# A change to a kernel

A Trainium2 kernel in raw Bass. Each change is traced through the code before it is run; then its result is given, and at the end why.

## The inputs

From the reference program:

~~~python
D_MODEL = 1024
BATCH = 1
SEQ = 256
DEPTH = 2
N_META = 16
D_ATTN = 512
D_REC = 512
D_MIX = D_ATTN + D_REC
ATTN_HEADS = 4
ATTN_HEAD_DIM = 64
V_HEAD_DIM = 2 * ATTN_HEAD_DIM
ROPE_DIM = ATTN_HEAD_DIM // 4
ROPE_THETA = 500000.0
REC_BLOCKS = 8
REC_BLOCK_DIM = D_REC // REC_BLOCKS
CONV_WIDTH = 4
LRU_C = 8.0
D_FF = -(-8 * D_MODEL // (3 * 256)) * 256
Q_BLOCK = 128
EPS = 1e-6
N_IN = 3 * D_ATTN + 2 * D_REC
GRID_W = 64
CTX_LEN = 256
NEG_INF = -1e30
MIX_WIDTH = D_MODEL
A_GROUPS = 4
A_CHUNK = 128
A_WIDTH = MIX_WIDTH // 2
A_GDIM = A_WIDTH // A_GROUPS
B_HEADS = 8
B_WIDTH = MIX_WIDTH - A_WIDTH
B_HDIM = B_WIDTH // B_HEADS
NA_ROWS = 8
NA_COLS = 16
NA_QCB = NA_COLS
NA_KCB = 2 * NA_COLS
C_HEADS = 16
C_KV_HEADS = 4
C_HDIM = D_MODEL // C_HEADS
C_QBLOCK = 128
ROPE_THETA_2 = 10000.0
D_FF_2 = 2816
CONV_W = 3
N_EVEN = (DEPTH + 1) // 2
N_ODD = DEPTH // 2
IN_AB = 2 * A_WIDTH + 3 * B_WIDTH
IN_C = (C_HEADS + 2 * C_KV_HEADS) * C_HDIM
_drawn_inputs = setup_inputs
def setup_inputs(seed=0):
    out = dict(first_inputs(seed))
    for name, value in second_inputs(seed + 1).items():
        if name != "x":
            out[name + "_2"] = value
    return out
def setup_inputs(seed=0):
    import zlib
    import numpy as np
    out = dict(_drawn_inputs(seed))
    spreads = {}
    factors = {'q_norm_g': 5.636,
     'k_norm_g': 4.985,
     'lambda_q2': 4.035,
     'subln_g': 3.866,
     'b_rg': 8.0,
     'b_ig': 8.0,
     'rec_norm_g': 3.589,
     'norm_ffn_g': 3.559,
     'a_b_s_2': 46.448,
     'a_v_g_2': 64.0,
     'b_rpb_2': 64.0,
     'c_q_g_2': 64.0,
     'c_k_g_2': 64.0,
     'conv_b_2': 52.867,
     'ctx_2': 3.201,
     'c_ctx_2': 3.305,
     'b_ada_2': 8.0,
     'norm_g_2': 6.278}
    for name, (base, spread) in spreads.items():
        noise = np.random.default_rng([zlib.crc32(name.encode()), seed]).standard_normal(out[name].shape)
        drawn = base * np.exp(spread * noise) if base else spread * noise
        out[name] = __import__('jax').numpy.asarray(drawn.astype(out[name].dtype))
    for name, factor in factors.items():
        out[name] = (out[name] * factor).astype(out[name].dtype)
    return out
~~~

## The kernel

This version passes the check below. Parts that the changes do not touch are left out, as marked.

~~~python
import math
from contextlib import ExitStack
import numpy as np
import concourse.bass as bass
from concourse import mybir
F32 = mybir.dt.float32
F32R = mybir.dt.float32r
ACT = mybir.ActivationFunctionType
ALU = mybir.AluOpType
AX_X = mybir.AxisListType.X
P = 128
D = 1024
# ... lines 13 to 44 left out
def rope_tables_second():
    t = np.arange(SEQ)
    inv = (np.float32(10000.0) ** (-np.arange(16, dtype=np.float32) / np.float32(16))).astype(np.float32)
    rows = (t // 64).astype(np.float32)[:, None] * inv
    cols = (t % 64).astype(np.float32)[:, None] * inv
    ang = np.concatenate([rows, cols], axis=-1).astype(np.float32)
# ... lines 51 to 60 left out
    both = np.concatenate([ident, ones, bones, spread], 1)
# ... lines 62 to 97 left out
def program(nc, hT, ctxT, params, lamv, wgate, wsb, rpb, c_both, c_first, c_second,
            w_in1, w_out1, w_gu1, w_dn1, w_ada, w_in2, w_out2, w_qkv, w_outc, w_up2, w_dn2, out):
    ctx = ExitStack()
    with ctx:
# ... lines 102 to 104 left out
        def S(name):
            if name not in sems:
                sems[name] = ctx.enter_context(nc.semaphore(name))
            return sems[name]
# ... lines 109 to 132 left out
        PB = ctx.enter_context(nc.psum_tensor("PB", [P, 4, 512], F32))
# ... lines 134 to 136 left out
        XH, XL = tiles(XH_t, 0, KD, 512), tiles(XL_t, 0, KD, 512)
# ... lines 138 to 172 left out
        class Linear:
# ... lines 174 to 224 left out
            def freed(self, i, s):
# ... lines 226 to 231 left out
                for t in range((self.n - self.lag) * self.tps, self.n * self.tps):
# ... lines 233 to 237 left out
                    if t == s * self.tps:
                        rows = []
                    if t >= s * self.tps:
                        rows.append(now)
                    if t == s * self.tps + self.tps - 1:
                        return rows
# ... lines 244 to 251 left out
        XV = (XH, XL)
# ... lines 253 to 274 left out
        class Norm:
# ... lines 276 to 295 left out
            def value(self, name, k, v=0):
                return {"n_sq": self.q0 + k + 1, "n_acc": self.a0 + k,
                        "n_xn": self.xn[v] + k + 1 if v < len(self.xn) else 0, "n_hi": self.h0 + v * KD + k + 1,
                        "x_ready": self.xr0 + v * KD + k + 1, "post": self.p0 + v * KD // 2 + k + 1}[name]
        class Joint:
# ... lines 301 to 325 left out
            def high(self, v, p):
                return "j_x", self.x0 + 8 * v + 2 * p + 1
# ... lines 328 to 345 left out
        def tiles_ready(n, v=None):
            v = len(n.groups) - 1 if v is None else v
            return lambda k: ("x_ready", n.value("x_ready", k, v))
# ... lines 349 to 385 left out
        for l in range(2):
            both = [(0, SEQ, (l, 0, A_MIX), (0, 0)), (SEQ, T2, (l, 1, A_MIX), (0, 1))]
            T = T2 if l == 0 else SEQ
            if l == 0:
# ... lines 390 to 401 left out
                mixed = lambda k: ("g_ready", k + 1) if k < 4 else ("a_low", 2 * (k - 3))
            else:
# ... lines 404 to 413 left out
                mixed = lambda k: ("a_low", 8 + k + 1)
            w = linear("copy", w_out2 if l == 0 else w_outc, 4, T, XV, mixed, dst=YV)
            plan.append(("linear", w))
            w.after = ("a_low", 8)
# ... lines 418 to 459 left out
        conv = [[tmp[:, F0 + (2 * j + x) * 512:F0 + (2 * j + x + 1) * 512] for x in range(2)] for j in range(2)]
        def tapv(l, t):
            return pcol(("fcw", l), t * 2 * FT, 2 * FT)
        def biasv(l):
            return pcol(("fcb", l), 0, 2 * FT)
        def av(l, v, n0, n):
            return tiles(ada, l * 96, 48, 2)[:, n0:n0 + n, v]
        def shiftc(l, shift, k):
            return av(l, shift[1], shift[0] + k, 1)
        GR = 4 * T1
        XR, GA, QQ, KK = (prj1[:, 4 * j:4 * j + 4, :] for j in range(4))
        def sp1(j):
            return tiles(big, FH * 512 + j * GR, 4, T1)
        XC, IG, AA = (tiles(Y, j * GR, 4, T1) for j in range(3))
        XCH, XCL = tiles(AL_t, 0, 4, T1), tiles(AL_t, GR, 4, T1)
        XCHf = tiles(AL_t.bitcast(F32), 0, 4, T1)
        RG, TT = XR, sp1(1)
        def o_bank(h):
            return PB[:, (0, 2, 1, 0)[h], :]
        ada_psum = ((PB[:, 3, 0:256], PB[:, 3, 256:512]), (PB[:, 1, 0:256], PB[:, 2, 0:256]))
        wg_raw = big[:, FH * 512 + 2 * GR:FH * 512 + 2 * GR + 1024]
        wgh_t, wgl_t = (AL_t[:, 2 * GR + j * 1024:2 * GR + (j + 1) * 1024] for j in (1, 2))
        wgh_f = AL_t.bitcast(F32)[:, 2 * GR + 1024:2 * GR + 2048]
        SQ1 = [sp1(3), sp1(3)]
        TA, TB = [sp1(0), sp1(1)], sp1(2)
        OB = sp1(0)
        m1_V = tiles(tmp, 0, 3, 512)
        m1_AT = [tmp[:, 1536 + j * 384:1536 + (j + 1) * 384] for j in range(2)]
        m1_P = [tiles(tmp, 2304 + j * 2 * T1, 2, T1) for j in range(2)]
        m1_A = [tmp[:, 2304 + 4 * T1 + j * T1:2304 + 4 * T1 + (j + 1) * T1] for j in range(2)]
        m1_row = [tmp[:, 2304 + 6 * T1 + j * T1:2304 + 6 * T1 + (j + 1) * T1] for j in range(2)]
        lr_row = Y[:, 3 * GR:3 * GR + T1]
        TQ = T1 // 4
        lr_q = m1_row[1][:, TQ:2 * TQ]
        c1c = cphase[:, 0:T1].unsqueeze(1)
        c1s = cphase[:, T1:2 * T1].unsqueeze(1)
        M0 = 2 * T1
        tail_mask = cphase[:, M0:M0 + T1]
        tri = cphase[:, M0 + T1:M0 + T1 + P]
        rot1 = cphase[:, M0 + T1 + P:M0 + T1 + 2 * P]
        band = [cphase[:, M0 + T1 + 2 * P + 56 * x:M0 + T1 + 2 * P + 56 * (x + 1)] for x in range(2)]
        rotg = [cphase[:, M0 + T1 + (2 + g) * P + 112:M0 + T1 + (3 + g) * P + 112] for g in range(2)]
        c2c = cphase[:, 0:SEQ].unsqueeze(1)
        c2s = cphase[:, SEQ:2 * SEQ].unsqueeze(1)
        window = cphase[:, 512:768].unsqueeze(1)
        rot2 = cphase[:, 768:896]
        mirror = cphase[:, 896:1024]
        wsT = tiles(cphase, 1024, 4, 128)
        bsb = cphase[:, 1024 + 512:1024 + 1024]
        a_V = tiles(tmp, 0, 4, 512)
        a_P = [[tmp[:, 2048 + (2 * j + c) * 512:2048 + (2 * j + c + 1) * 512] for c in range(2)] for j in range(3)]
# ... lines 511 to 516 stand in the diff
        m3_V = tiles(tmp, 0, 4, 256)
        rotg2 = [cphase[:, 1024 + g * P:1024 + (g + 1) * P] for g in range(2)]
        M3 = ((prj2[:, 8:10, :], 2, T2), (prj2[:, 0:4, 0:SEQ], 4, SEQ), (prj2[:, 4:8, 0:SEQ], 4, SEQ))
        turn_of = (2, 0, 1)
        m3_SQ = [tiles(big, 6144 + n * 1024, M3[n][1], M3[n][2]) for n in range(3)]
        m3_at = [1024 + (1, 2, 0)[n] * 1024 for n in range(3)]
        m3_TA = [tiles(tmp, m3_at[n], M3[n][1], M3[n][2]) for n in range(3)]
        m3_TB = [tiles(tmp, 4096, M3[n][1], SEQ) for n in range(3)]
        m3_row = [prj2[:, n, SEQ:T2] for n in range(3)]
        m3_RH = [AL_t[:, 4352 + n * SEQ:4352 + (n + 1) * SEQ] for n in range(3)]
        m3_RL = [AL_t[:, 3584 + n * SEQ:3584 + (n + 1) * SEQ] for n in range(3)]
        m3_RHf = [AL_t.bitcast(F32)[:, 4352 + n * SEQ:4352 + (n + 1) * SEQ] for n in range(3)]
        def quarters(b):
            return PB[:, b:b + 2, :].rearrange("p b (n t) -> p (b n) t", t=SEQ)
        m3_rot = [quarters(2), quarters(2), quarters(2)]
        m3_sums = [PB[:, b, 0:SEQ] for b in (3, 1, 1)]
        m3_bc = PB[:, 0:2, :].rearrange("p b (n t) -> p n b t", t=SEQ)
        raw_loaded = [S(f"raw_loaded{i}") for i in range(RAW)]
        raw_done = [S(f"raw_done{i}") for i in range(RAW)]
        def repeat(eng, n, step, body, loop=True):
            groups = n // step if loop else 0
            if groups >= 2:
                with eng.Fori(0, groups) as i:
                    for s in range(step):
                        body(i, s)
            else:
                groups = 0
            for s in range(groups * step, n):
                body(0, s)
        def first(i, s, n):
            return isinstance(i, int) and s < n
        head = lins[0].head()
        qkv_done = [x.a0 + x.n * x.outs for x in lins if x.lru and x.lru[1] == 4]
        block = ctx.enter_context(nc.Block())
        @block.sync
        def _(sp):
            for k in range(0, KD, 2):
                sp.dma_start(H1[:, k:k + 2, :], hT[k * P:(k + 2) * P].rearrange("(k p) t -> p k t", p=P)).then_inc(
                    S(f"hT_loaded{k // 2}"), 16)
            sp.dma_start(cboth[:, :], c_both[:, 0:384]).then_inc(S("cboth_loaded"), 16)
            sp.dma_start(tmp[:, 4480:4608], c_both[:, 384:512]).then_inc(S("spread_loaded"), 16)
            sp.dma_start(par[:, 0:8], params[:, 0:8]).then_inc(S("gain_loaded"), 16)
            nf = c_first.shape[1]
            def ada_load(slot, r):
                b, q = divmod(slot, 4)
                if r >= RAW:
                    sp.wait_ge(raw_done[r % RAW], 2 * (r // RAW))
                src = w_ada[8 * b + q // 2:8 * b + 8:2, :, q % 2 * 512:q % 2 * 512 + 512]
                sp.dma_start(RAWV[:, r % RAW, :].rearrange("p (g n) -> p g n", g=4),
                             src.rearrange("g p n -> p g n")).then_inc(raw_loaded[r % RAW], 16)
            def load(i, s, L):
# ... lines 568 to 602 left out
        def _(pe):
# ... lines 604 to 631 left out
            def out_early(L, o):
# ... lines 633 to 635 left out
                for k in L.early:
                    c = w + k * P
                    for m, (W, X) in enumerate(((WH_t, XH), (WH_t, XL), (WL_t, XH))):
                        pe.matmul(PA[:, (L.b0 + o) % 4, 0:L.T], W[:, c:c + P], X[:, k, L.x0:L.x0 + L.T],
                                  start=(k == L.early[0] and m == 0), stop=False)
            def linear_pe(L):
# ... lines 642 to 647 left out
                def body(i, s):
# ... lines 649 to 652 left out
                    for oo in range(L.outs):
# ... lines 654 to 656 left out
                        if first(i, o, 4):
                            if L.prev and not L.loop and not L.early:
                                name, value = L.prev.evacuated(L.prev.n * L.prev.outs - 4 + o)
                                pe.wait_ge(S(name), value)
# ... lines 661 to 669 left out
                        for n, k in enumerate(L.order):
                            if s == 0 and oo == 0:
                                name, value = L.ready(k)
                                pe.wait_ge(S(name), value)
# ... lines 674 to 697 left out
            def second_down(L):
                hi, lo = L.rhs
                w, bank = L.place(1, 0), (L.b0 + 1) % 4
                name, value = L.prev.evacuated(L.prev.n * L.prev.outs - 3)
                pe.wait_ge(S(name), value)
# ... lines 703 to 712 left out
            def four_tiles(L):
                hi, lo = L.rhs
                weights = [(L.place(s, oo), L.b0 + 2 * s + oo, s, oo) for s in range(2) for oo in range(2)]
                for o in range(4 if L.prev else 0):
                    name, value = L.prev.evacuated(L.prev.n * L.prev.outs - 4 + o)
                    pe.wait_ge(S(name), value)
                for v, (a, b, ready) in enumerate(L.parts):
# ... lines 720 to 727 left out
                    for k in range(0, KD, n):
                        if L.lead:
                            name, value = L.lead.high(v, k // 2)
                            pe.wait_ge(S(name), value)
                            step(k, hi)
                            step(k + 1, hi)
                        name, value = ready(k)
                        pe.wait_ge(S(name), value)
# ... lines 736 to 781 left out
            def norm_pe(n):
                norm_slots_pe(n, "start")
                pe.wait_ge(S("n_acc"), n.value("n_acc", KD - 1 - n.own))
# ... lines 785 to 787 left out
                for k in range(KD - 1 - n.own, KD):
                    x = acc if k == KD - 1 - n.own else own_squares(n, k)
                    if x is not acc:
                        pe.wait_ge(S("n_sq"), n.value("n_sq", k))
# ... lines 792 to 805 left out
                if n.writer:
                    name, value = n.writer.evacuated(n.writer.n * n.writer.outs - 1)
                    pe.wait_ge(S(name), value)
                for j in range(4):
                    r = slice(32 * j, 32 * j + 32)
# ... lines 811 to 817 left out
            def lru_gates(l, half):
# ... lines 819 to 827 left out
                for i in (2 * half, 2 * half + 1):
                    for g in range(2):
                        w = slice((g * 4 + i) * P, (g * 4 + i + 1) * P)
# ... lines 831 to 842 left out
            def spread_quarters(g):
                for i in range(4):
                    for j in range(4):
                        for c in range(2):
                            r, x = slice(32 * j, 32 * j + 32), 32 * j + 8 * i + 4 * c
# ... lines 848 to 885 left out
            def mix1_pe(l):
# ... lines 887 to 909 left out
                def scores(u):
                    if u >= 2:
                        pe.wait_ge(S("at_m"), 9 * l + u - 1)
                    for c in range(2):
                        r = slice(64 * c, 64 * c + 64)
# ... lines 915 to 925 left out
                def turn(u):
# ... lines 927 to 932 left out
                    for kb in range(qb + 1 if u else 3):
                        n = min(128, T1 - 128 * kb)
                        c = 128 * (qb + kb) if u else 128 * kb
                        mm = pe.transpose(PB[0:n, e % 2, c:c + 128], m1_A[u % 2][:, 128 * kb:128 * kb + n], ident)
                    mm.then_inc(S("at_T"), 1)
                def values(e, heads=range(4)):
# ... lines 939 to 944 left out
                    for v in [e - 1] if e else heads:
                        for kb in range(2 if e else 3):
                            n = min(128, T1 - 128 * kb)
                            if e:
                                o = PB[:, 2, 128 * kb:256]
                                x = at[0:n, 0:256] if kb == 0 else at[:, 256:384]
                            else:
                                o = PB[:, 2, 16 * v:16 * v + 16]
                                x = at[0:n, 128 * kb + TAIL * v + 16:128 * kb + TAIL * v + 32]
                            mm = pe.matmul(o, m1_V[0:n, kb, v * 128:(v + 1) * 128], x, start=(kb == 0),
                                           stop=(kb == (1 if e else 2)), skip_group_check=True)
                    if e or 3 in heads:
                        mm.then_inc(S("at_o"), 1)
                scores(0)
                scores(1)
                turn_values(2)
                ada_sums(A.first + 1, A.raw0 + 1)
                for u in range(9):
                    if u == 8:
                        values(3)
                    if u + 2 < 9:
                        scores(u + 2)
                    turn(u)
                    if u in (2, 3):
                        values(0, range(2 * u - 4, 2 * u - 2))
                    elif u in (4, 6):
                        values(u // 2 - 1)
                    if u == 3:
                        ada_turn()
                    if u in (0, 1, 4, 5, 6, 7):
                        n = 2 + u - 2 * (u >= 4)
                        ada_sums(A.first + n, A.raw0 + n)
                values(4)
                pe.wait_ge(S("at_m"), 9 * l + 9)
                pe.wait_ge(S("x_ready"), out.ready(4)[1])
                out_early(out, 0)
                ada_turn()
                pe.wait_ge(S("o_sq"), 2 * l + 1)
                row_sums(PB[:, 1, :], TB, (0, 1), banded(1))
                out_early(out, 1)
                pe.wait_ge(S("o_sq"), 2 * l + 2)
                row_sums(PB[:, 1, :], TB, (2, 3), banded(1)).then_inc(S("o_sum"), 1)
                out_early(out, 2)
                ada_sums(B.first, B.raw0)
                out_early(out, 3)
                pe.wait_ge(S("o_rc"), l + 1)
                for h in range(4):
                    if h == 3:
                        pe.wait_ge(S("o_n"), 4 * l + 1)
                    spread_rows(o_bank(h), m1_row[0][:, 0:TQ], h).then_inc(S("o_bc"), 1)
                ada_sums(B.first + 1, B.raw0 + 1)
            def attend_pe(second, n, scores, keys, value, beside):
                P0 = 16 * second
# ... lines 998 to 1007 stand in the diff
                    pe.wait_ge(S("a_ev"), 2 * P0 + 4 * v + 4)
                    if v >= 2:
                        pe.wait_ge(S("a_low"), P0 // 2 + v - 1)
# ... lines 1011 to 1017 stand in the diff
                for t in range(n + 4):
                    if t < n:
                        scores(t)
                    if 2 <= t < n + 2:
                        turn(t - 2)
                    beside(t)
                    if t >= 4 and t % 2 == 0:
                        values((t - 4) // 2)
            def gmlp_pe(L, o):
                if o == 1:
                    pe.wait_ge(S("g_v"), 1)
                    for i in range(4):
                        mm = pe.matmul(PB[:, 2, :], ones, prj2[:, 4 + i, :], start=(i == 0), stop=(i == 3))
                    mm.then_inc(S("g_sum"), 1)
                elif o == 2:
                    for i in range(4):
                        pe.wait_ge(S("g_sq"), i + 1)
                        mm = pe.matmul(PB[:, 3, :], ones, g_sq[:, i, :], start=(i == 0), stop=(i == 3))
                    mm.then_inc(S("g_sum"), 1)
                elif o == 4:
                    pe.wait_ge(S("g_n"), 4)
                    for n in range(4):
                        for g in range(4):
                            mm = pe.transpose(PB[:, n, g * 128:(g + 1) * 128],
                                              prj2[:, 4 + g, n * 128:(n + 1) * 128], ident)
                        mm.then_inc(S("g_T"), 1)
                elif o == 5:
                    pe.wait_ge(S("csecond_loaded"), 32)
                    pe.wait_ge(S("g_ev"), 4)
                    for g in range(4):
                        for n in range(4):
                            mm = pe.matmul(PB[:, g, n * 128:(n + 1) * 128], g_V[:, n, g * 128:(g + 1) * 128],
                                           wsT[:, g, :], start=True, stop=True)
                        mm.then_inc(S("g_m"), 1)
                elif o == 7:
                    pe.wait_ge(S("of_act"), L.a0)
                    pe.wait_ge(S("g_b"), 4)
                    for n in range(4):
                        for i in range(4):
                            mm = pe.transpose(PB[:, n, i * 128:(i + 1) * 128], prj2[:, 16 + i, n * 128:(n + 1) * 128],
                                              ident)
                        mm.then_inc(S("v2_T"), 1)
            def mix2_pe(before):
                pe.wait_ge(S("of_act"), before.a0 + before.n * before.outs)
                pe.wait_ge(S("v2_ev"), 4)
                pe.wait_ge(S("q2_ready"), 1)
                pe.wait_ge(S("bias_ready"), 1)
                def keys(p):
                    return range(4) if p % 4 < 2 else range(2, 4)
                def scores(p):
                    i, b = divmod(p, 4)
# ... lines 1069 to 1071 left out
                    for c in range(2):
                        r = slice(64 * c, 64 * c + 64)
# ... lines 1074 to 1082 left out
                attend_pe(0, 16, scores, keys,
                          lambda v, c, kb: a_V[:, kb, (v // 2 * 2 + c) * 64:(v // 2 * 2 + c) * 64 + 64], lambda t: None)
# ... lines 1085 to 1094 left out
            def spread_heads(n):
                pe.wait_ge(S("m3_rows"), turn_of[n] + 1)
                for j in range(4):
                    r = slice(32 * j, 32 * j + 32)
# ... lines 1099 to 1142 left out
            def mix3_pe(before):
# ... lines 1144 to 1150 left out
                def scores(p):
# ... lines 1152 to 1156 left out
                    for c in range(2):
                        r = slice(64 * c, 64 * c + 64)
# ... lines 1159 to 1161 left out
                def value(v, c, kb):
                    g = v // 4 * 2 + c
                    return m3_V[:, kb, g * 64:(g + 1) * 64]
                attend_pe(1, 16, scores, lambda p: range(4), value, last_values)
# ... lines 1166 to 1184 left out
        def _(dve):
# ... lines 1186 to 1196 left out
            def accumulate(n, k):
                if k == 0 or k >= KD - n.own:
                    return
                dve.wait_ge(S("n_sq"), n.value("n_sq", k))
                if k > 1:
                    dve.wait_ge(S("n_acc"), n.value("n_acc", k - 1))
# ... lines 1203 to 1212 left out
            def tail_product(J, k):
                name, value = J.yg(k)
                dve.wait_ge(S(name), value)
# ... lines 1216 to 1329 left out
            def norm_dve(n):
# ... lines 1331 to 1343 left out
                def scale(v, k):
                    a, b, gain, _ = n.groups[v]
                    if k >= 4:
                        dve.wait_ge(S("x_ready"), n.value("x_ready", k - 4, v))
# ... lines 1348 to 1350 left out
                def low(v, k):
                    a, b, _, shift = n.groups[v]
                    dve.wait_ge(S("n_hi"), n.value("n_hi", k, v))
                    if shift is None:
                        ins = dve.tensor_tensor(XL[:, k, a:b], scaled(a, b, k), XHf[:, k, a:b], ALU.subtract)
                    else:
                        ins = dve.scalar_tensor_tensor(XL[:, k, a:b], scaled(a, b, k), shiftc(n.l, shift, k),
# ... lines 1358 to 1371 left out
            def joint_dve(J):
# ... lines 1373 to 1393 left out
                def low(g):
                    v, p = divmod(g, 4)
                    dve.wait_ge(S("j_x"), J.x0 + 2 * g + 2)
                    k, c = slice(2 * p, 2 * p + 2), slice(SEQ * v, SEQ * v + SEQ)
                    dve.tensor_tensor(XL[:, k, c], j_xf[g % 2], XHf[:, k, c], ALU.subtract).then_inc(S("x_ready"), 1)
# ... lines 1399 to 1430 left out
            def update_dve(n, v):
                a, b, gain, _ = n.groups[v]
                for p in range(KD // 2 + 1):
                    if p < KD // 2:
                        if p >= 2:
                            dve.wait_ge(S("post"), n.value("post", p - 2, v))
# ... lines 1437 to 1439 left out
                    if p:
                        k = 2 * p - 2
                        dve.wait_ge(S("n_xn"), n.value("n_xn", k + 1, v))
# ... lines 1443 to 1501 left out
            def lru_dve(l, stage):
# ... lines 1503 to 1537 left out
                elif stage == 12:
                    dve.wait_ge(S("lr_hi"), l + 1)
                    dve.tensor_tensor(XL[:, 4:8, 0:T1], IG, XHf[:, 4:8, 0:T1], ALU.subtract).then_inc(S("x_ready"), 1)
# ... lines 1541 to 1573 left out
            def mix1_dve(l):
# ... lines 1575 to 1625 left out
                def o_low(h):
                    dve.wait_ge(S("o_hi"), 4 * l + h + 1)
                    dve.tensor_tensor(XL[:, h, 0:T1], OB[:, h, :], XHf[:, h, 0:T1], ALU.subtract).then_inc(S("x_ready"), 1)
# ... lines 1629 to 1636 left out
                VA, UU = prj2[:, 4:8, :], prj2[:, 0:4, :]
                if o == 1:
                    dve.wait_ge(S("g_sum"), 1)
                    link(dve.tensor_scalar(g_mu, PB[:, 2, :], 1.0 / 512, None, ALU.mult))
                    for i in range(4):
                        dve.tensor_tensor(VA[:, i, :], VA[:, i, :], g_mu, ALU.subtract).then_inc(S("g_vc"), 1)
                elif o == 2:
                    dve.wait_ge(S("g_rt"), 1)
                    link(dve.reciprocal(g_rt, g_rt))
                    for i in range(4):
                        dve.scalar_tensor_tensor(VA[:, i, :], VA[:, i, :], pcol("avg", i), g_rt, ALU.mult,
                                                 ALU.mult).then_inc(S("g_n"), 1)
                elif o == 5:
                    dve.wait_ge(S("csecond_loaded"), 32)
                    dve.wait_ge(S("g_u"), 1)
                    for g in range(4):
                        dve.wait_ge(S("g_m"), g + 1)
                        b = bsb[:, g * 128:(g + 1) * 128].unsqueeze(1).to_broadcast([P, 4, 128])
                        dve.tensor_tensor(VA[:, g, :].rearrange("p (n t) -> p n t", t=128),
                                          PB[:, g, :].rearrange("p (n t) -> p n t", t=128), b,
                                          ALU.add).then_inc(S("g_b"), 1)
                    for g in range(4):
                        dve.wait_ge(S("g_b"), g + 1)
                        dve.tensor_tensor(VA[:, g, :], VA[:, g, :], UU[:, g, :], ALU.mult).then_inc(S("g_y"), 1)
                elif o == 8:
                    dve.wait_ge(S("rpb_loaded"), 16 * 32)
                    dve.tensor_tensor(tiles(Y, 0, 16, 256), tiles(Y, 0, 16, 256),
                                      window.to_broadcast([P, 16, 256]), ALU.add).then_inc(S("bias_ready"), 1)
            def mix2_dve():
                def gmlp_low(t):
                    if 2 <= t < 6:
                        g = t - 2
                        dve.wait_ge(S("g_hi"), g + 1)
                        dve.tensor_tensor(XL[:, g, :], prj2[:, 4 + g, :], XHf[:, g, :],
                                          ALU.subtract).then_inc(S("g_ready"), 1)
                attend("a2", 0, 16, lambda p: 512 if p % 4 < 2 else 256, lambda v: (v // 2 + 4, v % 2 * 256), gmlp_low)
            def attend(name, P0, n, width, place, beside):
                def negmax(p):
                    dve.wait_ge(S(name + "_s"), p + 1)
                    for c in range(2):
                        if p >= 3:
                            dve.wait_ge(S(name + "_e"), 2 * p + c - 5)
                        dve.tensor_reduce(a_m[p % 3][:, c:c + 1], PA[:, 2 * (p % 2) + c, 0:width(p)], AX_X, ALU.max,
                                          negate=True).then_inc(S(name + "_m"), 1)
                def norm(p):
                    dve.wait_ge(S(name + "_e"), 2 * p + 2)
                    w = width(p)
                    link(dve.reciprocal(a_r[p % 3], a_s[p % 3]))
                    for c in range(2):
                        dve.tensor_scalar(a_P[p % 3][c][:, 0:w], a_P[p % 3][c][:, 0:w], a_r[p % 3][:, c:c + 1], None,
                                          ALU.mult).then_inc(S("a_p"), 1)
# ... lines 1688 to 1694 stand in the diff
                        negmax(t)
                    if 1 <= t <= n:
                        norm(t - 1)
                    if t >= 6 and t % 2 == 0:
                        lowv((t - 6) // 2)
                    beside(t)
                lowv(n // 2 - 1)
            def rope_straight(n):
                src, nt, w = M3[n]
                gain = cqg8 if n else pcol("ckg")
                last = dve.scalar_tensor_tensor(m3_TA[n][:, :, 0:SEQ], src[:, :, 0:SEQ], gain,
                                                c2c.to_broadcast([P, nt, SEQ]), ALU.mult, ALU.mult)
                if w > SEQ:
                    last = dve.tensor_scalar(m3_TA[n][:, :, SEQ:w], src[:, :, SEQ:w], gain, None, ALU.mult)
                link(last)
            def rope_turned(n):
                dve.wait_ge(S("m3_rot"), turn_of[n] + 1)
                dve.tensor_tensor(m3_TB[n], m3_rot[n][:, 0:M3[n][1], :], c2s.to_broadcast([P, M3[n][1], SEQ]),
                                  ALU.mult).then_inc(S("m3_t2"), 1)
            def rope_sum(n):
                dve.wait_ge(S("m3_t2"), turn_of[n] + 1)
                link(dve.tensor_tensor(m3_TA[n][:, :, 0:SEQ], m3_TA[n][:, :, 0:SEQ], m3_TB[n], ALU.add))
            def head_recip(n):
                dve.wait_ge(S("m3_rt"), turn_of[n] + 1)
                dve.reciprocal(m3_row[n], m3_row[n]).then_inc(S("m3_rc"), 1)
            def head_low(n):
                dve.wait_ge(S("m3_rh"), turn_of[n] + 1)
                dve.tensor_tensor(m3_RL[n], m3_row[n], m3_RHf[n], ALU.subtract).then_inc(S("m3_rows"), 1)
            def head_scale(n):
                dve.wait_ge(S("m3_bc"), 2 * turn_of[n] + 2)
                dst = M3[n][0] if n else tiles(big, 8 * 512, 4, SEQ)
                dve.tensor_tensor(dst.rearrange("p (n b) t -> p n b t", b=2),
                                  tiles(tmp, m3_at[n], 4, SEQ).rearrange("p (n b) t -> p n b t", b=2), m3_bc,
                                  ALU.mult).then_inc(S("m3_ready"), 1)
            def heads_dve(L, o):
                if o == 1:
                    dve.wait_ge(S("of_act"), L.a0)
                    dve.wait_ge(S(L.scaled[0]), L.scaled[1])
                    rope_straight(1)
                elif o == 2:
                    rope_turned(1)
                    rope_sum(1)
                    head_recip(1)
                elif o == 3:
                    head_low(1)
                    head_scale(1)
                elif o == 4:
                    dve.wait_ge(S("of_act"), L.a0)
                    rope_straight(2)
                    rope_turned(2)
                    rope_sum(2)
                    head_recip(2)
                elif o == 5:
                    head_low(2)
                    dve.wait_ge(S("of_act"), L.a0 + 2)
                    rope_straight(0)
                elif o == 6:
                    head_scale(2)
                    head_recip(0)
                    rope_turned(0)
                    head_low(0)
# ... lines 1756 to 1780 left out
        def _(act):
# ... lines 1782 to 1786 left out
            def split_hi(L, i, s, q):
# ... lines 1788 to 1790 left out
                act.activation(WH_t[:, w:w + L.cols], RAWV[:, r % RAW, part * UNIT:part * UNIT + L.cols],
                               ACT.Copy).then_inc(S("w_hi"), 1)
            unturned = []
            def ada_columns():
                while unturned:
                    b = unturned.pop()
                    act.wait_ge(S("ada_col"), b + 1)
                    act.activation(adag[:, 4 * b:4 * b + 4, :].rearrange("p j (t v) -> p j t v", v=2),
                                   ada_psum[b // 6][1].rearrange("p (t j r) -> p j t r", t=2, r=32)[:, :, :, 0:2],
                                   ACT.Copy).then_inc(S("ada_free"), 1)
            def ada_sums(slot, r):
# ... lines 1802 to 1804 left out
                if q == 3:
                    act.wait_ge(raw_done[r % RAW], 2 * (r // RAW) + 2)
                    act.activation(ada_rows(b), ada_psum[b // 6][0], ACT.Copy).then_inc(S("ada_row"), 1)
                    unturned.append(b)
            def square(n, k, src):
# ... lines 1810 to 1815 left out
                else:
                    if k >= 3:
                        act.wait_ge(S("n_acc"), n.value("n_acc", k - 2))
                    dst = sqb[k % 2]
                act.activation(dst[:, 0:n.T], src, ACT.Square).then_inc(S("n_sq"), 1)
            def tail_gain(J, k, ps):
# ... lines 1822 to 1829 left out
                name, value = J.yg(k)
                for v, a, gain, _, _ in J.halves:
                    y = YV[:, k, a:a + SEQ]
                    ins = act.activation(y, ps[:, a:a + SEQ] if J.copy else y, ACT.Copy, scale=modc(*gain, k))
                ins.then_inc(S(name), 1)
                act.wait_ge(S(name), value)
# ... lines 1836 to 1844 left out
            def linear_act(L):
# ... lines 1846 to 1848 left out
                def hidden_high(i, s, prod):
                    act.activation(AH[:, s + i * st, 0:T], prod, ACT.Copy).then_inc(S("hid_hi"), 1)
                def body(i, s):
# ... lines 1852 to 1859 left out
                    if L.kind in ("copy", "add"):
                        for q in range(L.outs):
# ... lines 1862 to 1874 left out
                            if L.kind == "copy":
                                o = L.outs * s + q
                                k = (0 if L.kt == FH else L.tile0) + o + i * (L.outs * st)
                                act.activation(L.dst[:, k, 0:T], PA[:, (L.b0 + o) % 4, 0:T], ACT.Copy).then_inc(S("of_act"), 1)
# ... lines 1879 to 1944 left out
            def joint_act(J):
# ... lines 1946 to 1956 left out
                for v, a, _, gain, shift in J.halves:
                    for p in range(4):
                        act.wait_ge(S("j_hn"), J.f0 + 4 * v + p + 1)
                        x = j_hn[p % 2]
                        for k in (2 * p, 2 * p + 1):
                            ins = act.activation(XH[:, k, a:a + SEQ], x[:, k % 2, :], ACT.Identity,
# ... lines 1963 to 1968 left out
                        if v and ahead:
                            L = J.host
                            act.wait_ge(S("out_ready"), L.tile(0, p // 2, p % 2))
                            act.activation(L.dst[:, L.tile0 + p, 0:L.T], PA[:, (L.b0 + p) % 4, 0:L.T],
                                           ACT.Copy).then_inc(S("of_act"), 1)
# ... lines 1974 to 1977 left out
            def norm_act(n, idx):
# ... lines 1979 to 1985 left out
                if idx == 0:
                    act.wait_ge(S("spread_loaded"), 16)
                    act.activation(spread[:, :], tmp[:, 4480:4608], ACT.Copy).then_inc(S("spread_ready"), 1)
# ... lines 1989 to 1998 left out
                act.activation(o, x, ACT.Copy).then_inc(S("n_cp"), 1)
                if n is second_start:
                    act.activation(arow, PB[:, 0, 0:T // 4], ACT.Copy)
# ... lines 2002 to 2005 left out
                for v, (a, b, _, shift) in enumerate(n.groups):
                    for k in range(KD):
                        act.wait_ge(S("n_xn"), n.value("n_xn", k, v))
                        if shift is None:
                            ins = act.activation(XH[:, k, a:b], scaled(a, b, k), ACT.Copy)
                        else:
                            ins = act.activation(XH[:, k, a:b], scaled(a, b, k), ACT.Identity,
# ... lines 2013 to 2028 left out
            def lru_act(l, stage, L):
                if stage == 0:
                    act.wait_ge(S("wg_loaded"), 16 * (l + 1))
                    act.activation(wgh_t, wg_raw, ACT.Copy).then_inc(S("wg_hi"), 1)
# ... lines 2033 to 2038 left out
                elif stage == 2:
                    act.wait_ge(S("lr_xc"), l + 1)
                    act.activation(XCH, XC, ACT.Copy).then_inc(S("lr_xh"), 1)
# ... lines 2042 to 2056 left out
                elif stage == 12:
                    act.wait_ge(S("lr_n"), l + 1)
                    act.activation(XH[:, 4:8, 0:T1], IG, ACT.Copy).then_inc(S("lr_hi"), 1)
# ... lines 2060 to 2090 left out
            def mix1_act(l):
                out, A, B = mix_ada[l]
                def evac_v(t):
                    n = min(128, T1 - 128 * t)
                    act.wait_ge(S("v_T"), 3 * l + t + 1)
                    act.activation(m1_V[0:n, t, :], PB[0:n, 2, :], ACT.Copy).then_inc(S("v_ev"), 1)
# ... lines 2097 to 2099 left out
                act.activation(lr_row, PB[:, 1, 0:T1], ACT.Copy).then_inc(S("lr_cp"), 1)
# ... lines 2101 to 2108 left out
                def evac_T(e):
# ... lines 2110 to 2112 left out
                    if e:
                        ins = act.activation(m1_AT[e % 2], PB[:, e % 2, 0:384], ACT.Copy)
                    else:
                        act.activation(m1_AT[0][:, 0:256], PB[:, 0, 0:256], ACT.Copy)
                        ins = act.activation(m1_AT[0][0:T1 - 256, 256:384], PB[0:T1 - 256, 0, 256:384], ACT.Copy)
                    ins.then_inc(S("at_ev"), 1)
                def evac_O(e):
                    act.wait_ge(S("at_o"), 5 * l + e + 1)
                    if e:
                        ins = act.activation(OB[:, e - 1, 0:256], PB[:, 2, 0:256], ACT.Copy)
                    else:
                        ins = act.activation(OB[:, :, 256:T1], PB[:, 2, 0:64].rearrange("p (h t) -> p h t", t=16),
                                             ACT.Copy)
                    ins.then_inc(S("at_oe"), 1)
                def squares(h):
                    act.wait_ge(S("at_oe"), 5 * l + h + 3)
                    act.activation(TB[:, h:h + 2, :], OB[:, h:h + 2, :], ACT.Square).then_inc(S("o_sq"), 1)
                exps(0)
                exps(1)
                evac_v(2)
                for u in range(9):
                    if u + 2 < 9:
                        exps(u + 2)
                    if u == 8:
                        evac_O(3)
                    if u % 2 == 0:
                        evac_T(u // 2)
                    elif u >= 3:
                        evac_O((u - 3) // 2)
                    if u == 7:
                        lru_act(l, 12, None)
                        root_table()
                    if u in (2, 8):
                        n = 3 if u == 2 else 7
                        ada_sums(A.first + n, A.raw0 + n)
                    elif u == 3:
                        ada_columns()
                squares(0)
                evac_O(4)
                squares(2)
                ada_columns()
                act.wait_ge(S("o_sum"), l + 1)
                act.activation(m1_row[0][:, 0:TQ], PB[:, 1, 0:TQ], ACT.Sqrt, bias=eps, scale=1.0 / 128).then_inc(S("o_rt"), 1)
                for h in range(4):
                    act.wait_ge(S("o_n"), 4 * l + h + 1)
                    act.activation(XH[:, h, 0:T1], OB[:, h, :], ACT.Copy).then_inc(S("o_hi"), 1)
            def attend_act(name, P0, n, place, kbs, beside):
                def exps(p):
                    w = kbs(p) * 128
                    for c in range(2):
                        act.wait_ge(S(name + "_m"), 2 * p + c + 1)
                        if p >= 3:
                            act.wait_ge(S("a_T"), 2 * (P0 + p) + c - 5)
                        act.activation(a_P[p % 3][c][:, 0:w], PA[:, 2 * (p % 2) + c, 0:w], ACT.Exp,
                                       bias=a_m[p % 3][:, c:c + 1],
                                       accum_out=a_s[p % 3][:, c:c + 1]).then_inc(S(name + "_e"), 1)
                def evac_T(p):
                    v = p // 2
                    for c in range(2):
                        act.wait_ge(S("a_T"), 2 * (P0 + p) + c + 1)
                        if v >= 2:
# ... lines 2174 to 2185 stand in the diff
                    if 2 <= t < n + 2:
                        evac_T(t - 2)
                    if t >= 5 and t % 2 == 1:
                        high((t - 5) // 2)
                    beside(t)
            def gmlp_act(L, o):
                VA, UU = prj2[:, 4:8, :], prj2[:, 0:4, :]
                if o == 0:
                    act.wait_ge(S("of_act"), L.a0)
                    act.activation(VA, VA, ACT.Gelu_apprx_tanh).then_inc(S("g_v"), 1)
                    act.activation(UU, UU, ACT.Gelu_apprx_tanh).then_inc(S("g_u"), 1)
                elif o == 1:
                    for i in range(4):
                        act.wait_ge(S("g_vc"), i + 1)
                        act.activation(g_sq[:, i, :], prj2[:, 4 + i, :], ACT.Square).then_inc(S("g_sq"), 1)
                elif o == 2:
                    act.wait_ge(S("g_sum"), 2)
                    act.activation(g_rt, PB[:, 3, :], ACT.Sqrt, bias=eps, scale=1.0 / 512).then_inc(S("g_rt"), 1)
                elif o == 4:
                    for n in range(4):
                        act.wait_ge(S("g_T"), n + 1)
                        act.activation(g_V[:, n, :], PB[:, n, :], ACT.Copy).then_inc(S("g_ev"), 1)
                elif o == 7:
                    for n in range(4):
                        act.wait_ge(S("v2_T"), n + 1)
                        act.activation(a_V[:, n, :], PB[:, n, :], ACT.Copy).then_inc(S("v2_ev"), 1)
                elif o == 8:
                    act.wait_ge(S("of_act"), L.a0 + 4)
                    act.activation(prj2[:, 8:12, :], prj2[:, 8:12, :], ACT.Copy, scale=0.125).then_inc(S("q2_ready"), 1)
            def mix2_act():
                def gmlp_high(t):
                    if t < 4:
                        act.wait_ge(S("g_y"), t + 1)
                        act.activation(XH[:, t, :], prj2[:, 4 + t, :], ACT.Copy).then_inc(S("g_hi"), 1)
                attend_act("a2", 0, 16, lambda v: (v // 2 + 4, v % 2 * 256), lambda p: 4 if p % 4 < 2 else 2, gmlp_high)
            def head_squares(n):
                act.activation(m3_SQ[n], M3[n][0], ACT.Square).then_inc(S("m3_sq"), 1)
            def head_roots(n):
                act.wait_ge(S("m3_sum"), turn_of[n] + 1)
                act.activation(m3_row[n], m3_sums[n], ACT.Sqrt, bias=eps, scale=1.0 / 64).then_inc(S("m3_rt"), 1)
            def head_high(n):
                act.wait_ge(S("m3_rc"), turn_of[n] + 1)
                act.activation(m3_RH[n], m3_row[n], ACT.Copy).then_inc(S("m3_rh"), 1)
            def heads_act(L, o):
                if o == 0:
                    ada_columns()
                elif o == 1:
                    act.wait_ge(S("of_act"), L.a0)
                    act.wait_ge(S(L.scaled[0]), L.scaled[1])
                    head_squares(1)
                elif o == 2:
                    head_roots(1)
                elif o == 3:
                    head_high(1)
                    act.wait_ge(S("of_act"), L.a0 + 4)
                    head_squares(2)
                elif o == 4:
                    head_roots(2)
# ... lines 2244 to 2249 left out
            def mix3_act():
                for n in range(2):
                    act.wait_ge(S("v3_T"), n + 1)
                    act.activation(m3_V[:, 2 * n:2 * n + 2, :], PB[:, 2 + n, :].rearrange("p (n c) -> p n c", c=256),
                                   ACT.Copy).then_inc(S("v3_ev"), 1)
# ... lines 2255 to 2336 left out
    both, first_c, second_c = constant_columns()
# ... lines 2338 to 2369 left out
~~~

## The check

Each version is built for the chip and then run in the instruction-level simulator with its race detector on. The run must end, and the outputs must be finite and agree with the reference within bounds. A version can fail by a data race, a semaphore race, a deadlock, NaN or inf, wrong values, a read of memory that it has not written, or a refusal by the build. The simulator fills memory that was never written with NaN and refuses most reads of bytes that still belong to an earlier tile.

## Change 1, to the kernel above

~~~diff
--- before.py
+++ after.py
@@ -511,6 +511,10 @@
         def a_PT(second, j):
             at = ((8192, 0), (6144, 8192))[second][j]
             return [tiles(big, at + c * 1024, 4, 256) for c in range(2)]
+        def turned_bank(u, c):
+            return PB[:, 1 + (2 * u + c) % 3, :]
+        def value_bank(v, rows=slice(0, P)):
+            return PB[rows, 0, v % 2 * 256:v % 2 * 256 + 256]
         a_m, a_s, a_r = ([small[:, c + 2 * j:c + 2 * j + 2] for j in range(3)] for c in (21, 27, 40))
         g_mu = g_rt = big[:, 10752:11264]
         g_sq, g_V = tiles(tmp, 0, 4, 512), tiles(tmp, 2048, 4, 512)
@@ -998,10 +1002,10 @@
                 def turn(p):
                     for c in range(2):
                         pe.wait_ge(S("a_p"), 2 * (P0 + p) + c + 1)
-                        if P0 + p:
-                            pe.wait_ge(S("a_ev"), 2 * (P0 + p) + c - 1)
+                        if 2 * (P0 + p) + c >= 3:
+                            pe.wait_ge(S("a_ev"), 2 * (P0 + p) + c - 2)
                         for kb in range(len(keys(p))):
-                            mm = pe.transpose(PB[:, 2 + c, kb * 128:(kb + 1) * 128],
+                            mm = pe.transpose(turned_bank(P0 + p, c)[:, kb * 128:(kb + 1) * 128],
                                               a_P[p % 3][c][:, kb * 128:(kb + 1) * 128], ident)
                         mm.then_inc(S("a_T"), 1)
                 def values(v):
@@ -1011,7 +1015,7 @@
                     blocks = keys(2 * v)
                     for j, kb in enumerate(blocks):
                         for c in range(2):
-                            mm = pe.matmul(PB[64 * c:64 * c + 64, v % 2, 0:256], value(v, c, kb),
+                            mm = pe.matmul(value_bank(v, slice(64 * c, 64 * c + 64)), value(v, c, kb),
                                            a_PT(second, v % 2)[c][:, j, :],
                                            start=(j == 0), stop=(j == len(blocks) - 1))
                     mm.then_inc(S("a_o"), 1)
@@ -1688,7 +1692,7 @@
                 def lowv(v):
                     k, col = place(v)
                     dve.wait_ge(S("a_hi"), P0 // 2 + v + 1)
-                    dve.tensor_tensor(XL[:, k, col:col + 256], PB[:, v % 2, 0:256],
+                    dve.tensor_tensor(XL[:, k, col:col + 256], value_bank(v),
                                       XHf[:, k, col:col + 256], ALU.subtract).then_inc(S("a_low"), 1)
                 for t in range(n + 4):
                     if t < n:
@@ -2174,12 +2178,12 @@
                             act.wait_ge(S("a_o"), P0 // 2 + v - 1)
                         m = kbs(p)
                         act.activation(a_PT(P0 // 16, v % 2)[c][:, 0:m, (p % 2) * 128:(p % 2) * 128 + 128],
-                                       PB[:, 2 + c, 0:m * 128].rearrange("p (n t) -> p n t", t=128),
+                                       turned_bank(P0 + p, c)[:, 0:m * 128].rearrange("p (n t) -> p n t", t=128),
                                        ACT.Copy).then_inc(S("a_ev"), 1)
                 def high(v):
                     k, col = place(v)
                     act.wait_ge(S("a_o"), P0 // 2 + v + 1)
-                    act.activation(XH[:, k, col:col + 256], PB[:, v % 2, 0:256], ACT.Copy).then_inc(S("a_hi"), 1)
+                    act.activation(XH[:, k, col:col + 256], value_bank(v), ACT.Copy).then_inc(S("a_hi"), 1)
                 for t in range(n + 4):
                     if t < n:
                         exps(t)
~~~

### Trace

1. The hunks, in order.
 - Hunk 1 adds `turned_bank(u, c)`, PB bank `1 + (2u+c) % 3`, and `value_bank(v, rows)`, PB bank 0, columns 0:256 for even v and 256:512 for odd v.
 - Hunk 2, PE `turn`: the guard on `a_ev` becomes `2*(P0+p)+c-2` once `2*(P0+p)+c` is 3 or more. The transpose output moves from bank 2+c to `turned_bank`.
 - Hunk 3, PE `values`: the matmul output moves from bank v%2 to a half of bank 0.
 - Hunk 4, DVE `lowv`: the PSUM input moves to `value_bank(v)`.
 - Hunk 5, ACT `evac_T` reads `turned_bank`, and ACT `high` reads `value_bank(v)`.

2. Shapes and operands. A transposed tile has at most 4 blocks of 128 fp32, which is 512 columns and one bank. A value output is 256 fp32 columns; two fill the 2 KiB of bank 0 exactly. Row slices 0:64 and 64:128 are kept. ACT and DVE may read PSUM, and `lowv` has one PSUM input, with `XHf` in SBUF. No operand is illegal.

3. Does the rotated turn bank get overwritten too early? Let n = 2(P0+p)+c, so the bank is 1+n%3 and its previous user is n-3. `evac_T` increments `a_ev` once per n, so evacuation of n-3 brings the count to n-2.
 - n=0,1,2 take banks 1,2,3 with no `a_ev` wait. Their earlier contents are the V transposes, and `mix2_pe` waits `v2_ev` 4.
 - n=3 (p=1, c=1) takes bank 1 and waits `a_ev` 1, which is n=0 evacuated.
 - n=16 takes bank 2 and waits 14, which is n=13, also bank 2.
 - n=31 takes bank 2 and waits 29, which is n=28, bank 2.
 The same wait orders ACT's read of the bank before PE's write of that bank. The rotation closes.

4. Does the reader agree with the writer at the second attention? There P0=16, so p=0, c=0 is n=32, bank 3, and c=1 is n=33, bank 1. `evac_T` calls `turned_bank(P0 + p, c)` with the same numbers. The waits are 30 and 31. The V evacuations from banks 2 and 3 stand in `mix3_act` ahead of its attend. `turn` waits `a_p`, which follows `exps`, behind those copies on ACT's strict FIFO, whose increments are at completion. The body of `last_values` is left out, so nothing is rested on it.

5. Do the start flags spoil sums in the shared bank 0? The Trainium skill's PSUM page says a first matmul clears the written bits over the whole 2 KiB bank in the quadrants it writes, not the data. `values(v+1)` therefore clears the bits of v's half. All accumulating matmuls of v were issued earlier on PE, and the page says matmuls complete in program order. No v matmul follows the clear. Within one v, c=0 and c=1 lie in different quadrants. The sums stay right.

6. Is a half of bank 0 overwritten before its readers finish? `values(v)` keeps `if v >= 2: pe.wait_ge(S("a_low"), P0 // 2 + v - 1)`. For v=2 that is 1, so `lowv(0)` is done, and `lowv` follows `high` by `a_hi`. Same bytes are safe: v and v-2 share a half, and v-2 is finished.

7. Is the neighbouring half's access ordered, now that both lie in one bank? Formerly v and v+1 used banks 0 and 1; now both use bank 0 on all four quadrants.
 - `values(1)`: its waits are `a_ev` 2*P0+8 and no `a_low`. With P0=0 that is `a_ev` 8, evacuation of p=3.
 - ACT at t=5 runs `exps(5)`, `evac_T(3)`, then `high(0)`. The eighth `a_ev` comes from `evac_T(3)`, c=1, just before `high(0)`. `high(0)` waits only `a_o` 1.
 - PE reaches `values(1)` at t=6 after `turn(4)`, which waits `a_p` 9 and 10 and `a_ev` 6 and 7. DVE gives those by `norm(4)` at its t=5, and `norm(4)` needs `exps(4)`, at ACT's t=4, before `high(0)`.
 So nothing printed makes PE wait on `a_hi` or on `a_low` 1 here. Once `a_ev` is 8, `high(0)` reads bank 0 columns 0:256 while `values(1)` writes columns 256:512.

8. Could the left-out `scores` waits order them? The lines 1069 to 1071 are hidden. The printed need of scores(6) is that PA banks 0 and 1 are released by `exps(4)`, which precedes `high(0)`. Nothing visible draws a dependency on `a_hi`.

9. DVE. `lowv(0)` runs at t=6 after `negmax(6)` and `norm(5)`, and waits `a_hi` 1. `values(1)` does not wait for it, so a DVE read of bank 0 also stands against PE's write. In a middle trip, `values(4)` waits `a_low` 3, that is `lowv(2)`, while `high(3)` and `lowv(3)` remain free. In the last trip, `values(7)` waits `a_low` 6, leaving `lowv(6)` free. There is also ACT `high(v+1)` against DVE `lowv(v)`: `high(v+1)` waits only `a_o` v+2, so the two reads of bank 0 are unordered.

10. Does a different column range excuse this? The Trainium skill's PSUM page says two engines on the same bank and quadrant at once collide even at disjoint columns, reads against reads included, and the chip does not stall for it. The outputs span all 128 partitions, so no quadrant is apart.

11. Is there a deadlock or a lost increment? Counts of `a_T`, `a_ev`, `a_o`, `a_hi` and `a_low` are unchanged, and the weaker turn wait only lets PE start earlier. No cycle arises.

12. Weighing. The rotation, the flags and the same-byte reuse all close. Open on every trip after the first is PE's write of one half of bank 0 against ACT's and DVE's reads of the other half, with near-certain overlap since `high(v)` follows the releasing `a_ev` directly. The forecast is a PSUM bank conflict reported as a data race, first at `values(1)` against `high(0)`. The remaining doubt is whether an order hides in the left-out lines.

Verdict before the run: it fails with a data race (chance of passing: 13 in 100).

### Result

The version failed with a data race.

~~~text
PsumBankConflict: PSUM bank conflict (core 0): PE WRITE(PB) and the earlier Activation READ(PB) both use PSUM bank 4, partitions 0-31, and nothing orders them: the earlier instruction is Activation instruction #657 and engine PE is only synchronized with Activation instructions through #656.
Prior Instruction I-17269 : ACT Activation wait:S[a_o]>=1 out=[dt.float32r@XH_t_set+2048:[[4096, 128], [1, 256]]] in=[dt.float32@PB_set:[[2048, 128], [1, 256]], 0, 1, 0] func=ActivationFunctionType.Copy  update:S[a_hi]++1
Current Instruction I-7436 :  PE Matmult wait:S[a_ev]>=8 out=[dt.float32@PB_set+256:[[2048, 64], [1, 256]]] in=[dt.float32@big_set:[[11264, 128], [1, 256]], dt.float32@tmp_set+1024:[[5120, 128], [1, 64]]] start_tensor_calc=True stop_tensor_calc=False tile_size=(128, 64) tile_position=(0, 0) 
~~~

## Trying a fix

Step 7 found it: PE's `I-7436`, waiting `a_ev` 8, is `values(1)` writing PB columns from 256; Activation #657 is `high(0)`, and PE is synchronized through #656. A repair needs `lowv(v - 1)` finished before `values(v)`, which also orders step 9's reads.

~~~diff
--- before.py
+++ after.py
@@ -1011,6 +1011,6 @@
                 def values(v):
                     pe.wait_ge(S("a_ev"), 2 * P0 + 4 * v + 4)
-                    if v >= 2:
-                        pe.wait_ge(S("a_low"), P0 // 2 + v - 1)
+                    if v >= 1:
+                        pe.wait_ge(S("a_low"), P0 // 2 + v)
                     blocks = keys(2 * v)
                     for j, kb in enumerate(blocks):
~~~

Now `lowv(v - 1)`, behind `high(v - 1)`, precedes `values(v)`, and `high(v)` follows by `a_o`, so bank 0 has one user at a time. No cycle shows: `lowv(v - 1)` stands at DVE trip 2v+4 and needs `scores(2v+4)` and earlier work, all issued before `values(v)`. Rotation counts still close. The risk is the unprinted `last_values` and the second attention's unprinted DVE companion, which may rest on the old bank use. Chance of passing: 86 in 100.

The patched version passed the check.

The pass confirms that one earlier wait suffices for the simulator's check; the patched version was not run on a chip. The fault is cured: `values(v)` no longer overlaps `high(v-1)` or `lowv(v-1)`, an overlap one bank cannot allow. `value_bank` would now need only one half. The forecast has `lowv(v - 1)` need `scores(2v+4)`; that holds for v up to 5, since `if t < n` ends scores at 15.

## Why change 1 failed

The Trainium skill's PSUM page decides it: two engines must not use one bank and quadrant at once, even in disjoint columns. Before the change, `PB[64 * c:64 * c + 64, v % 2, 0:256]` put neighbouring `v` in different banks, so the two-deep `a_low` wait sufficed. By the same page an overlap on a chip raises PSUM_COLLISION and mostly spoils the read, so a run on a chip could give wrong values; it was not run there.

The trace in hindsight. Step 7 decided it, and step 10 supplied the bank rule.

Step 9 is false in "`high(v+1)` waits only `a_o` v+2, so the two reads of bank 0 are unordered". For v=0 to 4, `exps(2v+7)` precedes `high(v+1)` on ACT and waits for `negmax(2v+7)`, which DVE issues after `lowv(v)`. Only v=5 and 6 stay open on the printed lines. The patched version orders those too, since `values(v+1)` waits for `lowv(v)` and `high(v+1)` waits for `values(v+1)`.

Steps 4 and 8 touched left-out lines. The failing run settles step 8: PE had not been synchronized with `high(0)`, so no hidden wait in `scores` covers it.

To carry over. When two rotating PSUM buffers that share a quadrant are folded into halves of one bank, recheck each reuse wait against the neighbouring buffer's readers: a wait that is two buffers deep guards the bytes but not the bank.
